# A change to a kernel

A Trainium2 kernel in Tile. Each change is traced through the code before it is run; then its result is given, and at the end why.

## The inputs

From the reference program:

~~~python
D_MODEL = 1024
BATCH = 1
SEQ = 1024
DEPTH = 1
MIX_WIDTH = D_MODEL
GMLP_WIDTH = MIX_WIDTH // 2
RWKV_WIDTH = MIX_WIDTH - GMLP_WIDTH
HEAD_DIM = 64
GMLP_HEADS = GMLP_WIDTH // HEAD_DIM
RWKV_HEADS = RWKV_WIDTH // HEAD_DIM
CHUNK = 128
DECAY_LORA = 32
ICLR_LORA = 32
GATE_LORA = 96
RWKV_PROJ = 3 * RWKV_WIDTH + DECAY_LORA + ICLR_LORA + GATE_LORA
IN_WIDTH = 2 * GMLP_WIDTH + RWKV_PROJ
N_GROUPS = 4
EXPERTS_PER_GROUP = 8
N_EXPERTS = N_GROUPS * EXPERTS_PER_GROUP
TOP_K = 2
EXPERT_HIDDEN = 512
MOE_BLOCK = 128
RMS_EPS = 1e-6
LN_EPS = 1e-5
GN_EPS = 64e-5
kernel_name = "hybrid_gmlp_rwkv7_hmoe_block"
~~~

The reference program's inputs, by name, type and shape:

~~~text
x: float32 [1, 1024, 1024]
c: float32 [1, 1024]
ada_w: float32 [1, 1024, 6144]
ada_b: float32 [1, 6144]
norm1_g: float32 [1, 1024]
w_in: float32 [1, 1024, 2720]
gmlp_ln_w: float32 [1, 512]
gmlp_ln_b: float32 [1, 512]
gmlp_ws: float32 [1, 8, 128, 128]
gmlp_bs: float32 [1, 8, 128]
rwkv_mu: float32 [1, 1696]
rwkv_w0: float32 [1, 512]
rwkv_w2: float32 [1, 32, 512]
rwkv_a0: float32 [1, 512]
rwkv_a2: float32 [1, 32, 512]
rwkv_g2: float32 [1, 96, 512]
rwkv_k_k: float32 [1, 512]
rwkv_k_a: float32 [1, 512]
rwkv_r_k: float32 [1, 8, 64]
rwkv_gn_w: float32 [1, 512]
rwkv_gn_b: float32 [1, 512]
w_out: float32 [1, 1024, 1024]
norm2_g: float32 [1, 1024]
router_group_w: float32 [1, 1024, 4]
router_group_b: float32 [1, 4]
router_expert_w: float32 [1, 1024, 32]
router_expert_b: float32 [1, 32]
moe_w_gate: float32 [1, 32, 1024, 512]
moe_w_up: float32 [1, 32, 1024, 512]
moe_w_down: float32 [1, 32, 512, 1024]
final_norm_g: float32 [1024]
~~~

## The kernel

This version passes the check below. Parts that the changes do not touch are left out, as marked.

~~~python
import math
from contextlib import ExitStack
import concourse.bass as bass
import concourse.tile as tile
from concourse import mybir
from concourse.masks import make_identity
from concourse._compat import with_exitstack
F32 = mybir.dt.float32
F32R = mybir.dt.float32r
I32 = mybir.dt.int32
AF = mybir.ActivationFunctionType
OP = mybir.AluOpType
AX = mybir.AxisListType
PSUM = bass.MemoryType.PSUM
DRAM = bass.MemoryType.DRAM
P = 128
D = 1024
S = 1024
KT = D // P
NT = S // P
GW = 512
HD = 64
C = 64
NC_ = S // C
NEXP = 32
NG = 4
EPG = 8
GATE = 96
FH = 512
CAP = 1024
KAPPA = math.exp(-0.5)
RMS_EPS = 1e-6
LN_EPS = 1e-5
GN_EPS = 64e-5
W_GR, W_SOLVE, W_CH = 1.0, 14.0, 0.8
@with_exitstack
def hybrid_block(ctx, tc, a, out, dbg=None):
# ... lines 38 to 40 left out
    const = ctx.enter_context(tc.tile_pool(name="const", bufs=1))
    dram = ctx.enter_context(tc.tile_pool(name="dram", bufs=1, space=DRAM))
    psmm = ctx.enter_context(tc.tile_pool(name="psmm", bufs=2, space=PSUM))
    pst = ctx.enter_context(tc.tile_pool(name="pst", bufs=2, space=PSUM))
    psc = ctx.enter_context(tc.tile_pool(name="psc", bufs=3, space=PSUM))
    psy = ctx.enter_context(tc.tile_pool(name="psy", bufs=1, space=PSUM))
    h2d = dram.tile([S + P, D], F32, name="h2d")
    accd = dram.tile([S + P, D], F32, name="accd")
    yd = [dram.tile([P, KT, S // 2], F32, name=f"yd{i}") for i in range(2)]
    xTd = dram.tile([P, KT, S // 2], F32, name="xTd")
    modd = dram.tile([4, D], F32, name="modd")
    tabd = dram.tile([NEXP * CAP, 2], I32, name="tabd")
    def mm512():
        return psmm.tile([P, 512], F32, name="mm")
    def c512():
        return psc.tile([P, 512], F32, name="pch")
    def t512():
        return pst.tile([P, 512], F32, name="tt")
    ident = const.tile([P, P], F32, name="ident")
    make_identity(nc, ident)
    ones = const.tile([P, P], F32, name="ones")
    nc.vector.memset(ones, 1.0)
    one11 = ones[0:1, 0:1]
    bones = const.tile([P, P], F32, name="bones")
# ... lines 65 to 67 left out
    hones = const.tile([P, 2], F32, name="hones")
# ... lines 69 to 71 left out
    sel = const.tile([P, 4], F32, name="sel")
# ... lines 73 to 75 left out
    up = const.tile([P, P], F32, name="up")
    nc.gpsimd.affine_select(out=up, in_=ones, pattern=[[1, P]], compare_op=OP.is_ge, fill=0.0,
                            base=0, channel_multiplier=-1)
    ups = const.tile([P, P], F32, name="ups")
    nc.gpsimd.affine_select(out=ups, in_=ones, pattern=[[1, P]], compare_op=OP.is_gt, fill=0.0,
                            base=0, channel_multiplier=-1)
    gmask = const.tile([P, P], F32, name="gmask")
# ... lines 83 to 86 left out
    ccol = const.tile([P, 8], F32, name="ccol")
    with tc.tile_pool(name="cr", bufs=1, side="right") as cr:
        crow = cr.tile([8, P], F32, name="crow")
# ... lines 90 to 93 left out
    VN = [("norm1_g", 8), ("rwkv_k_k", 4), ("rwkv_k_a", 4), ("rwkv_r_k", 4),
          ("rwkv_w0", 4), ("rwkv_a0", 4), ("rwkv_gn_w", 4), ("rwkv_gn_b", 4), ("gmlp_ln_w", 4), ("gmlp_ln_b", 4), ("mu", 12)]
    nrow = sum(n for _, n in VN) + 2
    vcol = const.tile([P, nrow], F32, name="vcol")
    vo = {}
    def col(name, i=0):
        j = vo[name] + i
        return vcol[:, j:j + 1]
    nhalf = const.tile([P, 16], F32, name="nhalf")
    nc.vector.memset(nhalf, -0.5)
    omm = const.tile([P, 14], F32, name="omm")
    negkk = const.tile([P, 4], F32, name="negkk")
    omka = const.tile([P, 4], F32, name="omka")
    def rsqrt_small(dst, src, scale, eps, n):
        nc.vector.tensor_scalar(dst, src, scale, eps, op0=OP.mult, op1=OP.add)
        nc.gpsimd.tensor_tensor(dst, dst, nhalf[:, :n], op=OP.pow)
    LW = const.tile([P, GW], F32, name="LW")
    LG = const.tile([GATE, GW], F32, name="LG")
    def small_loads():
        with tc.tile_pool(name="vr", bufs=1) as vr:
            rows = vr.tile([nrow, P], F32, name="rows")
# ... lines 115 to 136 left out
    A1 = const.tile([P, KT], F32, name="A1")
    sh1 = const.tile([P, KT], F32, name="sh1")
    R0 = 2 * GW
    HS = S // 2
    left, right = ExitStack(), ExitStack()
    hp = right.enter_context(tc.tile_pool(name="hp", side="right", bufs=1))
    wpool = right.enter_context(tc.tile_pool(name="wp", side="right", bufs=2))
    gp = right.enter_context(tc.tile_pool(name="gp", side="right", bufs=1))
    xp = right.enter_context(tc.tile_pool(name="xp", side="right", bufs=2))
    def ada_load(s, k, pool, bufs):
        aw = pool.tile([P, D], F32, name="aw", bufs=bufs)
        nc.sync.dma_start(aw, a["ada_w"][k * P:(k + 1) * P, s * D:(s + 1) * D])
        return aw
    def ada_section(s, pool, bufs, ahead=2):
        pm = psy.tile([P, 512], F32, name="py")
# ... lines 152 to 160 left out
        ab = pool.tile([P, 256], F32, name="ab", bufs=1)
        nc.scalar.dma_start(ab[0:P:32, :], a["ada_b"][:, s * D:(s + 1) * D].rearrange("o (j f) -> (o j) f", j=4))
        mr = pool.tile([P, 256], F32, name="mr", bufs=1)
# ... lines 164 to 172 left out
    def mod_cols(s, mr):
        pc = t512()
        for k in range(KT):
            nc.tensor.matmul(pc[:, k:k + 1], mr[:, (k % 2) * P:(k % 2) * P + P], sel[:, k // 2:k // 2 + 1],
                             start=True, stop=True)
        if s == 0:
            nc.vector.tensor_copy(sh1, pc[:, 0:8])
        else:
            nc.vector.scalar_tensor_tensor(A1, pc[:, 0:8], 1.0, vcol[:, vo["norm1_g"]:vo["norm1_g"] + 8],
                                           op0=OP.add, op1=OP.mult)
    def split(hi, lo, raw):
        nc.scalar.activation(hi, raw, AF.Copy)
        nc.vector.tensor_sub(lo, raw, hi.bitcast(F32))
    class Stream:
        def __init__(self):
            self.jobs, self.raws, self.parts = [], {}, {}
            self.nl = self.ns = 0
            self.eng = nc.gpsimd
        def add(self, src, fn, room=None):
            self.jobs.append((src, fn, room))
        def load(self, upto):
            while self.nl < min(upto, len(self.jobs)):
                src = self.jobs[self.nl][0]
                raw = wpool.tile([P, 512], F32, name="wraw", bufs=3)[:, 0:src.shape[1] * src.shape[2]]
                nc.sync.dma_start(raw.rearrange("p (k f) -> p k f", k=src.shape[1]), src)
                self.raws[self.nl] = raw
                self.nl += 1
        def split(self, upto):
            while self.ns < min(upto, len(self.jobs)):
                nk, n = self.jobs[self.ns][0].shape[1:]
                hi = wpool.tile([P, 512], F32R, name="whi", bufs=3)[:, 0:nk * n]
                lo = wpool.tile([P, 512], F32R, name="wlo", bufs=3)[:, 0:nk * n]
                raw = self.raws.pop(self.ns)
                nc.scalar.activation(hi, raw, AF.Copy)
                self.eng.tensor_tensor(lo, raw, hi.bitcast(F32), op=OP.subtract)
                self.parts[self.ns] = tuple(x_.rearrange("p (k f) -> p k f", k=nk) for x_ in (hi, lo))
                self.ns += 1
        def use(self, i):
            self.load(i + 3)
            self.split(i + 2)
            return self.jobs[i][1](*self.parts.pop(i))
    stream = Stream()
    def norm_x(xt):
        ss = xp.tile([P, 2], F32, name="ss", bufs=4)
        for i in range(2):
            nc.scalar.activation(mm512(), xt[:, i * 512:(i + 1) * 512], AF.Square, accum_out=ss[:, i:i + 1])
        nc.vector.tensor_add(ss[:, 0:1], ss[:, 0:1], ss[:, 1:2])
        rsqrt_small(ss[:, 0:1], ss[:, 0:1], 1.0 / D, RMS_EPS, 1)
        nc.vector.tensor_scalar(xt, xt, ss[:, 0:1], None, op0=OP.mult)
    def modulate(dst, src, k, eng):
        if eng is nc.scalar:
            nc.scalar.activation(dst, src, AF.Identity, bias=sh1[:, k:k + 1], scale=A1[:, k:k + 1])
        else:
            nc.vector.tensor_scalar(dst, src, A1[:, k:k + 1], sh1[:, k:k + 1], op0=OP.mult, op1=OP.add)
    H, Z, V = {}, {}, {}
    def new_h(hf):
        H[hf] = (hp.tile([P, KT, HS], F32R, name="hh"), hp.tile([P, KT, HS], F32R, name="hl"))
        return H[hf]
    def x_transposes():
        def load(t):
            xt = xp.tile([P, D], F32, name="aw", bufs=2)
            nc.sync.dma_start(xt, xv[4 + t])
            return xt
        xt = load(0)
        yield
        for t in range(4):
            norm_x(xt)
            yield
            xo = xp.tile([P, D], F32, name="aw", bufs=2).rearrange("p (k t) -> p k t", k=KT)
# ... lines 242 to 251 left out
    def make_h(hf):
        hh, hl = new_h(hf)
        for k in range(0, KT, 2):
            xk = xp.tile([P, D], F32, name="aw", bufs=2).rearrange("p (k t) -> p k t", k=2)
            nc.sync.dma_start(xk, xTd[:, k:k + 2, :])
            h_rows(hh, hl, xk, k, 2)
            yield 0.5
    def h_rows(hh, hl, xk, k0, n):
        for k in range(n):
            modulate(hh[:, k0 + k, :], xk[:, k, :], k0 + k, nc.scalar)
            modulate(xk[:, k, :], xk[:, k, :], k0 + k, nc.vector)
            nc.vector.tensor_sub(hl[:, k0 + k, :], xk[:, k, :], hh[:, k0 + k, :].bitcast(F32))
    def proj_jobs(hf, c0, done, m=P, room=None):
        box = {}
        def half(q, whi, wlo):
# ... lines 267 to 269 left out
            for kk in range(4):
                k = 4 * q + kk
                for j, (w_, h_) in enumerate(((whi, hh), (whi, hl), (wlo, hh))):
                    nc.tensor.matmul(box["ps"][0:m], w_[:, kk, :], h_[:, k, :], start=(k == 0 and j == 0),
                                     stop=(k == KT - 1 and j == 2))
                yield 0.65
            if q == 1:
                r_ = done(box["ps"])
                if r_ is not None:
                    yield from r_
        for q in range(2):
            stream.add(w_in[:, 4 * q:4 * q + 4, c0:c0 + m], lambda hi, lo, q=q: half(q, hi, lo),
                       room if q == 0 else None)
    carry = const.tile([P, 14], F32, name="carry")
    nc.gpsimd.memset(carry, 0.0)
    Sbd = []
    def shift_mix(ps, mi, out_t, rows=slice(0, P)):
        mz = ep.tile([P, HS + 1], F32, name="mz", bufs=1)
        mu_c = vcol[:, vo["mu"] + mi:vo["mu"] + mi + 1]
        nc.gpsimd.tensor_copy(mz[rows, 0:1], carry[rows, mi:mi + 1])
        nc.scalar.activation(mz[rows, 1:HS + 1], ps[rows], AF.Copy, scale=mu_c[rows])
        nc.vector.scalar_tensor_tensor(out_t[rows], ps[rows], omm[rows, mi:mi + 1], mz[rows, 0:HS],
                                       op0=OP.mult, op1=OP.add)
        nc.gpsimd.tensor_copy(carry[rows, mi:mi + 1], mz[rows, HS:HS + 1])
    def e2(tag="e2", bufs=6):
        return ep.tile([P, HS], F32, name=tag, bufs=bufs)
    def lora_jobs(hf):
        o = 64 * hf
        def doneA(ps):
            shift_mix(ps, 12, LZ, rows=slice(o, o + 64))
            nc.scalar.activation(LZ[o:o + 32, :], LZ[o:o + 32, :], AF.Tanh)
            if hf == 0:
                nc.gpsimd.tensor_copy(carry[64:128, 12:13], carry[0:64, 12:13])
        def doneB(ps):
            Z[hf, "G"] = zg = rp.tile([GATE, HS], F32, name="zg", bufs=2)
            shift_mix(ps, 13, zg, rows=slice(0, GATE))
            nc.scalar.activation(zg, zg, AF.Sigmoid)
        proj_jobs(hf, R0 + 1536 - o, doneA, 64 + o)
        proj_jobs(hf, R0 + 1600, doneB, GATE)
    live = [0]
    def rkv_jobs(hf, ct):
        for i in range(3):
            def done(ps, i=i):
                live[0] += 1
                zt = ep.tile([P, HS], F32, name="zv" if i == 2 else "zrk", bufs=4)
                shift_mix(ps, 4 * i + ct, zt)
                Z[hf, ct, i] = zt
            proj_jobs(hf, R0 + 512 * i + ct * P, done, room=lambda: live[0] < 6)
    def store_y(hf, k, src):
        nc.gpsimd.dma_start(yd[hf][:, k, :], src)
    U = {}
    def unit_prelude(hf, cp):
        cts = (2 * cp, 2 * cp + 1)
        X = U[hf, cp] = {"v": []}
        AR = X["AR"] = [rp.tile([P, 8, 2, C], F32, name="AR", bufs=4) for _ in cts]
        yb = X["yb"] = [rp.tile([P, HS], F32, name="yb", bufs=4) for _ in cts]
        nsq = X["nsq"] = rp.tile([P, 32], F32, name="nsq", bufs=2)
        PC = X["PC"] = rp.tile([P, 2, 8], F32, name="PC", bufs=2)
# ... lines 328 to 331 left out
        for l, ct in enumerate(cts):
            cs = slice(ct * P, (ct + 1) * P)
            while (hf, ct, 2) not in Z:
                yield (hf, ct, 2)
            r_, k_, v_ = [Z.pop((hf, ct, i)) for i in range(3)]
# ... lines 337 to 351 left out
            Pi = ep.tile([P, 8, C + 1], F32, name="Pi", bufs=1)
# ... lines 353 to 365 left out
            kb = ep.tile([P, 8, 2, C], F32, name="kb", bufs=2)
# ... lines 367 to 385 left out
    def group_norm(hf, cp, X, py, w):
        cts = (2 * cp, 2 * cp + 1)
        yn = ec.tile([P, 8, HD], F32, name="yn", bufs=1)
        nc.scalar.activation(yn, py.rearrange("p a l (h d) -> p (a l h) d", h=2), AF.Copy)
        st = ec.tile([P, 8, 6], F32, name="gst", bufs=2)
        mv = ec.tile([P, 8, 2], F32, name="gmv", bufs=2)
        rv = ec.tile([P, 8], F32, name="grv", bufs=2)
# ... lines 393 to 412 left out
        for l, ct in enumerate(cts):
            cs = slice(ct * P, (ct + 1) * P)
            yt = ec.tile([P, 256], F32, name="yt", bufs=2)
# ... lines 416 to 424 left out
    def rwkv_unit(hf, cp):
        cts = (2 * cp, 2 * cp + 1)
        X = U.pop((hf, cp))
        AR, kbs, nsq, PC = X["AR"], X["kb"], X["nsq"], X["PC"]
        VU = rp.tile([P, 8, 256], F32, name="VU")
        KB = [rp.tile([P, 8, P], F32, name="KB", bufs=2) for _ in cts]
        GM = rp.tile([P, 32, P], F32, name="GM")
# ... lines 432 to 467 left out
        AY = ec.tile([P, 32, 32], F32, name="AY", bufs=1)
        Tq = ec.tile([64, 32, 32], F32, name="Tq", bufs=1)
        tmp = ec.tile([64, 256], F32, name="tmpq", bufs=1)
# ... lines 471 to 507 left out
        def akv(c):
            pr = c512()
            for l, h, r, o in heads:
                nc.tensor.matmul(pr[64:128, o], GM[0:64, l * 16 + 2 * c + h, 0:64], VU[0:64, c, o], start=(l + h == 0),
                                 stop=(c + hf == 0), skip_group_check=True)
            return pr
        pr = akv(0)
        py = None
        for c in range(8):
# ... lines 517 to 524 left out
            R = ec.tile([P, 256], F32, name="R", bufs=2)
            nc.vector.tensor_copy(R[64:128, :], pr[64:128, 0:256])
            if c % 4 == 0:
                py = psy.tile([P, 512], F32, name="py").rearrange("p (a l f) -> p a l f", a=2, l=2)
            t0 = (c % 2) * 64
            if not first:
                for l, h, r, o in heads:
                    nc.tensor.matmul(py[t0:t0 + 64, (c % 4) // 2, l, r], AR[l][:, c, 1, :], S_old[l][:, r],
                                     start=(c % 4 < 2 and l + h == 0), stop=False, skip_group_check=True)
            yield W_CH
            pu = c512()
# ... lines 536 to 541 left out
            if cg < NC_ - 1:
                pS = c512()
                for l, h, r, o in heads:
                    nc.tensor.matmul(pS[r, o], KB[l][:, c, r], VU[:, c, o], start=True, stop=True)
                for l, h, r, o in heads:
                    if first:
                        nc.vector.tensor_copy(S_new[l][r, r], pS[r, o])
                    else:
                        nc.vector.scalar_tensor_tensor(S_new[l][r, r], S_old[l][r, r], PC[r, l, c:c + 1], pS[r, o],
                                                       op0=OP.mult, op1=OP.add)
            for l, h, r, o in heads:
                nc.tensor.matmul(py[t0:t0 + 64, (c % 4) // 2, l, r], GM[:, l * 16 + 2 * c + h, 64:128], VU[:, c, o],
                                 start=(first and l + h == 0), stop=True, skip_group_check=True)
            if c % 4 == 3:
                bg.append(group_norm(hf, cp, X, py, c // 4))
                next(bg[-1])
            yield W_CH
    O = {}
    Mrun = const.tile([P, NEXP], F32, name="Mrun")
    ebase = const.tile([P, NEXP], F32, name="ebase")
    desc = const.tile([P, EPG], F32, name="desc")
    tokid = const.tile([P, NT], I32, name="tokid")
    tokp1 = const.tile([P, NT], F32, name="tokp1")
    def outproj_setup():
        op = O["op"] = right.enter_context(tc.tile_pool(name="op", bufs=1, side="right"))
        nc.vector.memset(Mrun, 0.0)
        nc.gpsimd.iota(ebase, pattern=[[CAP, NEXP]], base=0, channel_multiplier=0, allow_small_or_imprecise_dtypes=True)
        nc.gpsimd.iota(desc, pattern=[[-1, EPG]], base=EPG, channel_multiplier=0, allow_small_or_imprecise_dtypes=True)
        nc.gpsimd.iota(tokid, pattern=[[P, NT]], base=0, channel_multiplier=1)
        nc.gpsimd.iota(tokp1, pattern=[[P, NT]], base=1, channel_multiplier=1, allow_small_or_imprecise_dtypes=True)
        slotno = O["slotno"] = op.tile([P, P], F32, name="slotno")
        nc.gpsimd.iota(slotno, pattern=[[1, P]], base=0, channel_multiplier=0, allow_small_or_imprecise_dtypes=True)
        for nm, shape in (("gate1", [P, D]), ("A2", [P, D]), ("sh2", [P, D]), ("RW", [P, KT, NG + NEXP]), ("RB", [P, NG + NEXP])):
            O[nm] = op.tile(shape, F32, name=nm)
        nc.gpsimd.dma_start(O["RW"][:, :, 0:NG], a["router_group_w"].rearrange("(p k) f -> p k f", k=KT))
        nc.gpsimd.dma_start(O["RW"][:, :, NG:], a["router_expert_w"].rearrange("(p k) f -> p k f", k=KT))
        nc.gpsimd.dma_start(O["RB"][:, 0:NG], a["router_group_b"].to_broadcast([P, NG]))
        nc.gpsimd.dma_start(O["RB"][:, NG:], a["router_expert_b"].to_broadcast([P, NEXP]))
        n2g = op.tile([P, D], F32, name="x1", bufs=4)
        nc.gpsimd.dma_start(n2g, a["norm2_g"].to_broadcast([P, D]))
        for i_, nm in enumerate(("gate1", "sh2", "A2")):
            nc.gpsimd.dma_start(O[nm], modd[i_:i_ + 1, :].to_broadcast([P, D]))
        nc.vector.scalar_tensor_tensor(O["A2"], O["A2"], 1.0, n2g, op0=OP.add, op1=OP.mult)
    wov = a["w_out"].rearrange("(k p) f -> p k f", p=P)
    def y_split(t, yh, yl, yr):
        nc.scalar.dma_start(yr, yd[t // 4][:, :, (t % 4) * P:(t % 4 + 1) * P])
        nc.scalar.activation(yh, yr, AF.Copy)
        nc.vector.tensor_sub(yl, yr, yh.bitcast(F32))
    def outproj_a():
        op = O["op"]
        yh, yl = new_h("y")
        x1s = []
        for t in range(4):
            ts_ = slice(t * P, (t + 1) * P)
            y_split(t, yh[:, :, ts_], yl[:, :, ts_], xp.tile([P, D], F32, name="aw", bufs=2).rearrange("p (k t) -> p k t", k=KT))
            x1 = op.tile([P, D], F32, name="x1", bufs=4)
            nc.scalar.dma_start(x1, xv[t])
            x1s.append(x1)
            yield 0.5
        box = {}
        def part(cg, q, wh, wl):
            if q == 0:
                box["pz"] = [mm512() for _ in range(2)]
            pz = box["pz"]
            cs = slice(cg * 256, cg * 256 + 256)
            for t in range(4):
                ts_ = slice(t * P, (t + 1) * P)
                o = pz[t // 2][:, (t % 2) * 256:(t % 2) * 256 + 256]
                for kk in range(2):
                    k = 2 * q + kk
                    for j, (h_, w_) in enumerate(((yh, wh), (yh, wl), (yl, wh))):
                        nc.tensor.matmul(o, h_[:, k, ts_], w_[:, kk, :], start=(t % 2 == 0 and k == 0 and j == 0),
                                         stop=(k == KT - 1 and j == 2), skip_group_check=True)
                yield 0.65
            if q < 3:
                return
            gy = op.tile([P, 4, 256], F32, name="gy")
            for i in range(2):
                nc.vector.tensor_tensor(gy[:, 2 * i:2 * i + 2, :], pz[i].rearrange("p (t f) -> p t f", t=2),
                                        O["gate1"][:, cs].unsqueeze(1).to_broadcast([P, 2, 256]), op=OP.mult)
            for t in range(4):
                nc.gpsimd.tensor_tensor(x1s[t][:, cs], x1s[t][:, cs], gy[:, t, :], op=OP.add)
            yield 0.1
        n0 = len(stream.jobs)
        for cg in range(4):
            for q in range(4):
                stream.add(wov[:, 2 * q:2 * q + 2, cg * 256:(cg + 1) * 256], lambda hi, lo, cg=cg, q=q: part(cg, q, hi, lo))
        for i in range(n0, len(stream.jobs)):
            yield from stream.use(i)
        O["x1"] = x1s
    def outproj_b():
        op, ow = O["op"], O["ow"]
        O["tab"] = psy.tile([P, 512], F32, name="py")[:, 0:2 * NEXP]
        yh, yl = new_h("y2")
        for t in range(4):
            ts_ = slice(t * P, (t + 1) * P)
            y_split(4 + t, yh[:, :, ts_], yl[:, :, ts_], xp.tile([P, D], F32, name="aw", bufs=2).rearrange("p (k t) -> p k t", k=KT))
        n0 = len(stream.jobs)
        box = {}
        def part(pair, nh, k, wh, wl):
            if k == 0:
                box["po"] = [mm512() for _ in range(2)]
                if nh == 0:
                    box["x1"] = []
                    box["ss"] = [T([P, 2], "ss2") for _ in range(2)]
                    for i in range(2):
                        x1 = op.tile([P, D], F32, name="x1", bufs=4)
                        nc.scalar.dma_start(x1, xv[4 + 2 * pair + i])
                        box["x1"].append(x1)
            for i in range(2):
                ts_ = slice((2 * pair + i) * P, (2 * pair + i + 1) * P)
                for j, (y_, w_) in enumerate(((yh, wh), (yh, wl), (yl, wh))):
                    nc.tensor.matmul(box["po"][i], y_[:, k, ts_], w_[:, 0, :], start=(k == 0 and j == 0),
                                     stop=(k == KT - 1 and j == 2))
                yield 0.65
            if k < KT - 1:
                return
            ns = slice(nh * 512, nh * 512 + 512)
            gy = op.tile([P, 4, 256], F32, name="gy")
            for i in range(2):
                g_ = gy[:, 2 * i:2 * i + 2, :].rearrange("p a f -> p (a f)")
                nc.vector.tensor_tensor(g_, box["po"][i], O["gate1"][:, ns], op=OP.mult)
                nc.vector.tensor_tensor(box["x1"][i][:, ns], box["x1"][i][:, ns], g_, op=OP.add)
                nc.scalar.activation(g_, box["x1"][i][:, ns], AF.Square, accum_out=box["ss"][i][:, nh:nh + 1])
            yield 0.1
        for pair in range(2):
            for nh in range(2):
                for k in range(KT):
                    stream.add(wov[:, k:k + 1, nh * 512:(nh + 1) * 512],
                               lambda hi, lo, pair=pair, nh=nh, k=k: part(pair, nh, k, hi, lo))
        def tail(t, x1, ss=None):
            h2 = ow.tile([P, D], F32, name="h2", bufs=4)
            second_norm(t, x1, h2, ss)
            for _ in range(6):
                yield
            L = yield from logits(h2, xp.tile([P, D], F32, name="aw", bufs=2))
            yield
            route(t, L)
        stream.eng = nc.vector
        queue = [tail(t, x1) for t, x1 in enumerate(O["x1"])]
        active = []
        def advance():
            if queue and len(active) < 3:
                active.append(queue.pop(0))
            for g in list(active):
                if next(g, "end") == "end":
                    active.remove(g)
        for i in range(n0, len(stream.jobs)):
            advance()
            if (i - n0) % 4 == 3:
                O["extra"]()
            yield from stream.use(i)
            if (i - n0) % 16 == 15:
                queue += [tail(4 + 2 * ((i - n0) // 16) + i_, box["x1"][i_], box["ss"][i_]) for i_ in range(2)]
        while queue or active:
            advance()
    def T(shape, nm, dt=F32):
        return O["op"].tile(shape, dt, name=nm, bufs=2)
    def second_norm(t, x1, h2, ss=None):
        ts_ = slice(t * P, (t + 1) * P)
        tmp = O["ow"].tile([P, D], F32, name="h2n", bufs=1)
        s2 = T([P, 1], "s2")
        if ss is None:
            nc.scalar.activation(tmp, x1, AF.Square, accum_out=s2)
        else:
            nc.vector.tensor_add(s2, ss[:, 0:1], ss[:, 1:2])
        r2 = T([P, 1], "r2")
        rsqrt_small(r2, s2, 1.0 / D, RMS_EPS, 1)
        nc.vector.scalar_tensor_tensor(tmp, x1, r2, O["A2"], op0=OP.mult, op1=OP.mult)
        perm = lambda v: v.rearrange("t (p k) -> t p k", k=KT)
        nc.vector.tensor_tensor(h2.rearrange("t (k p) -> t p k", k=KT), perm(tmp), perm(O["sh2"]), op=OP.add)
        nc.sync.dma_start(h2d[ts_, :], h2)
        nc.sync.dma_start(accd[ts_, :], x1)
    def logits(h2, h2T):
        h2T = h2T.rearrange("p (k t) -> p k t", k=KT)
        for g in range(2):
            pt = t512()
            for i in range(4):
                k = 4 * g + i
                nc.tensor.transpose(pt[:, i * P:(i + 1) * P], h2[:, k * P:(k + 1) * P], ident)
            nc.scalar.activation(h2T[:, 4 * g:4 * g + 4, :].rearrange("p k t -> p (k t)"), pt, AF.Copy)
        yield
        pl = t512()
        for k in range(KT):
            nc.tensor.matmul(pl[:, 0:NG + NEXP], h2T[:, k, :], O["RW"][:, k, :], start=(k == 0), stop=(k == KT - 1))
        L = T([P, NG + NEXP], "L")
        nc.vector.tensor_tensor(L, pl[:, 0:NG + NEXP], O["RB"], op=OP.add)
        return L
    ents = const.tile([P, NT, 2, 2], I32, name="ents")
    slis = const.tile([P, NT, 2], I32, name="slis")
    scatters = []
    def route(t, L):
        def first_max(xin, n, nm):
            m_ = T([P, 1], nm + "m")
            nc.vector.tensor_reduce(m_, xin, axis=AX.X, op=OP.max)
            q_ = T([P, n], nm + "q")
            nc.vector.scalar_tensor_tensor(q_, xin, m_, desc[:, EPG - n:EPG], op0=OP.is_equal, op1=OP.mult)
            b_ = T([P, 1], nm + "b")
            nc.vector.tensor_reduce(b_, q_, axis=AX.X, op=OP.max)
            nc.vector.tensor_scalar(q_, q_, b_, None, op0=OP.is_equal)
            return m_, q_
        gm, og = first_max(L[:, 0:NG], NG, "g")
        se = T([P, NG, EPG], "se")
        nc.vector.tensor_tensor(se, L[:, NG:].rearrange("p (g e) -> p g e", g=NG),
                                og.unsqueeze(2).to_broadcast([P, NG, EPG]), op=OP.mult)
        sl = T([P, EPG], "sl")
        nc.vector.tensor_reduce(sl, se.rearrange("p g e -> p e g"), axis=AX.X, op=OP.add)
        m1, o1 = first_max(sl, EPG, "a")
        s2l = T([P, EPG], "s2l")
        nc.vector.scalar_tensor_tensor(s2l, o1, -1e30, sl, op0=OP.mult, op1=OP.add)
        m2, o2 = first_max(s2l, EPG, "c")
        M = T([P, 2, NG, EPG], "M")
        for j, o_ in enumerate((o1, o2)):
            nc.vector.tensor_tensor(M[:, j], og.unsqueeze(2).to_broadcast([P, NG, EPG]),
                                    o_.unsqueeze(1).to_broadcast([P, NG, EPG]), op=OP.mult)
        M = M.rearrange("p j g e -> p j (g e)")
        Mc = T([P, NEXP], "Mc")
        nc.vector.tensor_add(Mc, M[:, 0], M[:, 1])
        pp = t512()
        nc.tensor.matmul(pp[:, 0:NEXP], ups, Mc, start=True, stop=False)
        nc.tensor.matmul(pp[:, 0:NEXP], ones, Mrun, start=False, stop=True)
        nc.vector.tensor_add(Mrun, Mrun, Mc)
        ngm = T([P, 1], "ngm")
        nc.vector.tensor_scalar(ngm, gm, -1.0, None, op0=OP.mult)
        eg = T([P, NG], "eg")
        sg = T([P, 1], "sg")
        nc.scalar.activation(eg, L[:, 0:NG], AF.Exp, bias=ngm, accum_out=sg)
        nm1 = T([P, 1], "nm1")
        nc.vector.tensor_scalar(nm1, m1, -1.0, None, op0=OP.mult)
        e2_ = T([P, 1], "e2_")
        nc.scalar.activation(e2_, m2, AF.Exp, bias=nm1)
        rk = T([P, 2], "rk")
        oh = O["ow"].tile([P, 2, P], F32, name="oh", bufs=2)
        for j in range(2):
            jk = T([P, NEXP], "jk")
            nc.vector.scalar_tensor_tensor(jk, M[:, j], 1.0, pp[:, 0:NEXP], op0=OP.mult, op1=OP.mult,
                                           accum_out=rk[:, j:j + 1])
            nc.vector.tensor_scalar(oh[:, j], O["slotno"], rk[:, j:j + 1], None, op0=OP.is_equal)
        val = O["ow"].tile([P, 2, 2, NEXP], F32, name="val", bufs=2)
        nc.vector.tensor_scalar(val[:, :, 0, :], M, tokp1[:, t:t + 1], None, op0=OP.mult)
        den = T([P, 1], "den")
        nc.vector.scalar_tensor_tensor(den, e2_, 1.0, sg, op0=OP.add, op1=OP.mult)
        ent = ents[:, t]
        entf = ent.bitcast(F32)
        nc.vector.reciprocal(entf[:, 0, 1:2], den)
        nc.vector.tensor_tensor(entf[:, 1, 1:2], entf[:, 0, 1:2], e2_, op=OP.mult)
        nc.vector.tensor_tensor(val[:, :, 1, :], M, entf[:, :, 1:2].to_broadcast([P, 2, NEXP]), op=OP.mult)
        for j in range(2):
            nc.tensor.matmul(O["tab"], oh[:, j], val[:, j].rearrange("p a e -> p (a e)"), start=(t + j == 0),
                             stop=(t == NT - 1 and j == 1), skip_group_check=True)
        nc.vector.tensor_copy(ent[:, :, 0], tokid[:, t:t + 1].to_broadcast([P, 2]))
        slf = T([P, 2], "slf")
        for j in range(2):
            jk = T([P, NEXP], "jk")
            nc.vector.scalar_tensor_tensor(jk, M[:, j], 1.0, ebase, op0=OP.mult, op1=OP.mult, accum_out=slf[:, j:j + 1])
        sli = slis[:, t]
        nc.vector.tensor_tensor(sli, slf, rk, op=OP.add)
        for j in range(2):
            scatters.append(lambda j=j: nc.gpsimd.indirect_dma_start(
                out=tabd, out_offset=bass.IndirectOffsetOnAxis(ap=sli[:, j:j + 1], axis=0), in_=ent[:, j, :], in_offset=None))
    WT = gp.tile([P, 8, P], F32, name="WT")
    bsb = gp.tile([P, 4, P], F32, name="bsb")
    def gmlp_consts():
        for h in range(8):
            nc.scalar.dma_start(bsb[64 * (h % 2):64 * (h % 2) + 64, h // 2, :], a["gmlp_bs"][h:h + 1, :].to_broadcast([64, P]))
        for g in range(2):
            pt = mm512()
            wr = xp.tile([P, D], F32, name="aw", bufs=2)[:, 0:512].rearrange("p (h s) -> p h s", h=4)
            nc.scalar.dma_start(wr, a["gmlp_ws"][4 * g:4 * g + 4].rearrange("h t s -> t h s"))
            for i in range(4):
                nc.tensor.transpose(pt[:, i * P:(i + 1) * P], wr[:, i, :], ident)
            nc.vector.tensor_tensor(WT[:, 4 * g:4 * g + 4, :], pt.rearrange("p (a f) -> p a f", a=4),
                                    up.unsqueeze(1).to_broadcast([P, 4, P]), op=OP.mult)
            yield 0.5
        pt = mm512()
        for h in range(8):
            nc.tensor.matmul(pt[64 * (h % 2):64 * (h % 2) + 64, (h // 2) * P:(h // 2 + 1) * P], ones[:, 0:64], WT[:, h, :],
                             start=True, stop=True)
        for i in range(4):
            nc.vector.scalar_tensor_tensor(bsb[:, i, :], pt[:, i * P:(i + 1) * P], col("gmlp_ln_b", i), bsb[:, i, :],
                                           op0=OP.mult, op1=OP.add)
    def v_jobs(hf):
        box = {}
        def part(cg, q, wh, wl):
            hh, hl = H[hf]
            if q == 0:
                box["pz"] = [mm512() for _ in range(2)]
                if cg == 0:
                    V[hf] = gp.tile([P, 4, GW], F32, name="v")
            pz, v = box["pz"], V[hf]
            for t in range(4):
                ts_ = slice(t * P, (t + 1) * P)
                o = pz[t // 2][:, (t % 2) * 256:(t % 2) * 256 + 256]
                for kk in range(2):
                    k = 2 * q + kk
                    for j, (h_, w_) in enumerate(((hh, wh), (hh, wl), (hl, wh))):
                        nc.tensor.matmul(o, h_[:, k, ts_], w_[:, kk, :], start=(t % 2 == 0 and k == 0 and j == 0),
                                         stop=(k == KT - 1 and j == 2), skip_group_check=True)
                yield 0.65
            if q < 3:
                return
            for t in range(4):
                nc.scalar.activation(v[:, t, cg * 256:(cg + 1) * 256], pz[t // 2][:, (t % 2) * 256:(t % 2) * 256 + 256],
                                     AF.Gelu_apprx_tanh)
            if cg == 0:
                return
            for t in range(4):
                st = gp.tile([P, 6], F32, name="lst", bufs=2)
                mv = gp.tile([P, 2], F32, name="lmv", bufs=2)
                rv = gp.tile([P, 1], F32, name="lrv", bufs=2)
                nc.vector.bn_stats(st, v[:, t, :])
                nc.vector.bn_aggr(mv, st)
                rsqrt_small(rv, mv[:, 1:2], 1.0, LN_EPS, 1)
                nc.vector.tensor_scalar(v[:, t, :], v[:, t, :], mv[:, 0:1], rv, op0=OP.subtract, op1=OP.mult)
        for cg in range(2):
            for q in range(4):
                stream.add(w_in[:, 2 * q:2 * q + 2, GW + cg * 256:GW + (cg + 1) * 256],
                           lambda hi, lo, cg=cg, q=q: part(cg, q, hi, lo))
    def u_jobs(hf):
        for i in range(4):
            def done(ps, i=i):
                v = V[hf]
                u = gp.tile([P, HS], F32, name="u", bufs=1)
                nc.scalar.activation(u, ps, AF.Gelu_apprx_tanh)
                px = mm512()
                for t in range(4):
                    for hh_ in range(2):
                        h = 2 * i + hh_
                        nc.tensor.matmul(px[64 * hh_:64 * hh_ + 64, t * P:(t + 1) * P], v[:, t, h * HD:(h + 1) * HD],
                                         WT[:, h, :], start=True, stop=True)
                    yield 0.3
                mx = gp.tile([P, 4, P], F32, name="mx", bufs=1)
                nc.vector.scalar_tensor_tensor(mx, px.rearrange("p (a f) -> p a f", a=4), col("gmlp_ln_w", i),
                                               bsb[:, i, :].unsqueeze(1).to_broadcast([P, 4, P]), op0=OP.mult, op1=OP.add)
                nc.gpsimd.tensor_tensor(u, u, mx.rearrange("p a f -> p (a f)"), op=OP.mult)
                store_y(hf, i, u)
            proj_jobs(hf, i * P, done)
    with tc.tile_pool(name="xs", bufs=1, side="right") as xs:
        xT = xs.tile([P, KT, HS], F32, name="xT")
        secs = [ada_section(sec, xs, 10, 8) for sec in range(2)]
        next(secs[0])
        small_loads()
        for t in range(4):
            xt = xs.tile([P, D], F32, name="xt", bufs=4)
            nc.scalar.dma_start(xt, xv[t])
            norm_x(xt)
            for g in range(2):
                pt = c512()
                for i in range(4):
                    k = 4 * g + i
                    nc.tensor.transpose(pt[:, i * P:(i + 1) * P], xt[:, k * P:(k + 1) * P], ident)
                nc.scalar.activation(xT[:, 4 * g:4 * g + 4, t * P:(t + 1) * P], pt.rearrange("p (k t) -> p k t", k=4), AF.Copy)
            for _ in range(2):
                next(secs[0], None)
        for s_ in secs:
            for _ in s_:
                pass
        tabi = xs.tile([P, 256, 2], I32, name="tabi")
        nc.gpsimd.memset(tabi, 0)
        nc.gpsimd.iota(tabi.rearrange("p (a b) c -> p a b c", a=2)[:, :, :, 0], pattern=[[0, 2], [1, P]], base=S,
                       channel_multiplier=0)
        nc.gpsimd.dma_start(tabd.rearrange("(p n) c -> p n c", p=P), tabi)
        zt_ = xs.tile([P, D], F32, name="zt_")
        nc.gpsimd.memset(zt_, 0.0)
        nc.gpsimd.dma_start(h2d[S:S + P, :], zt_)
        nc.gpsimd.dma_start(accd[S:S + P, :], zt_)
        hh, hl = new_h(0)
        h_rows(hh, hl, xT, 0, KT)
    rp = left.enter_context(tc.tile_pool(name="rp", bufs=1))
    ec = left.enter_context(tc.tile_pool(name="ec", bufs=1))
    ep_ = tc.tile_pool(name="ep", bufs=2, side="right")
    ep = ep_.__enter__()
    LZ = rp.tile([P, HS], F32, name="LZ")
    pong = [rp.tile([P, P], F32, name=f"Sp{l}") for l in range(2)]
    Sbd = [[pong[ct % 2], rp.tile([P, P], F32, name=f"Sbd{ct}")] for ct in range(4)]
# ... lines 917 to 919 left out
    def at_mark(fn):
        marks.append((len(stream.jobs), fn))
    for hf in range(2):
        if hf:
            at_mark(lambda: make_h(1))
        lora_jobs(hf)
        for ct in range(4):
            rkv_jobs(hf, ct)
            if ct == 1 and hf == 0:
                at_mark(gmlp_consts)
        v_jobs(hf)
        u_jobs(hf)
    def filler():
        xts = x_transposes()
        for i, (_, _, room) in enumerate(stream.jobs):
            if i >= 16:
                next(xts, None)
            for m, fn in marks:
                if m == i:
                    yield from fn()
            while room is not None and not room():
                yield None
            yield from stream.use(i)
        while not late:
            yield None
        ep_.__exit__(None, None, None)
        outproj_setup()
        yield from outproj_a()
        while "ow" not in O:
            yield None
        yield from outproj_b()
    late = []
    fill = filler()
    bg = []
    def step_bg(pre):
        for g in list(bg):
            if next(g, "end") == "end":
                bg.remove(g)
        if pre is not None:
            next(pre, None)
    def finish(pre):
        for key in pre:
            while key is not None and key not in Z:
                assert next(fill) is not None
    def drive(main, X, pre):
        credit = 0.0
        for w in main:
            credit += w
            while credit > 0:
                f = next(fill, None)
                if f is None:
                    break
                credit -= f
            step_bg(pre if "bg" in X else None)
        if pre is not None:
            finish(pre)
    units = [(hf, cp) for hf in range(2) for cp in range(2)]
    finish(unit_prelude(0, 0))
    for i, (hf, cp) in enumerate(units):
        drive(rwkv_unit(hf, cp), U[hf, cp], unit_prelude(*units[i + 1]) if i < 3 else None)
    while bg:
        next(fill, None)
        step_bg(None)
    left.close()
    mraw_ = tc.tile_pool(name="mraw", bufs=7)
    mraw = mraw_.__enter__()
# ... lines 986 to 988 left out
    def load_raw(src):
        raw = mraw.tile([P, 2048], F32, name="mraw")
        nc.sync.dma_start(raw.rearrange("p (k f) -> p k f", k=src.shape[1]), src)
        return raw
    gu_chunks = lambda gv, uv: [v[:, 4 * q:4 * q + 4, :] for q in range(2) for v in (gv, uv)]
    d_chunks = lambda dv: [dv[:, 2 * q:2 * q + 2, :] for q in range(2)]
    early = []
    first = gu_chunks(gview[0], uview[0]) + gu_chunks(gview[1], uview[1])[:3]
    O["extra"] = lambda: early.append(load_raw(first[len(early)])) if len(early) < len(first) else None
    ow_ = tc.tile_pool(name="ow", bufs=1)
    O["ow"] = ow_.__enter__()
    for n, _ in enumerate(fill):
        pass
    ow_.__exit__(None, None, None)
    right.close()
    dsp = ctx.enter_context(tc.tile_pool(name="dsp", bufs=1, side="right"))
    gate2 = dsp.tile([P, D], F32, name="gate2")
    nc.scalar.dma_start(gate2, modd[3:4, :].to_broadcast([P, D]))
    fing = dsp.tile([P, D], F32, name="fing")
    nc.scalar.dma_start(fing, a["final_norm_g"].to_broadcast([P, D]))
    mx_ = ExitStack()
    mhp = mx_.enter_context(tc.tile_pool(name="mhi", bufs=10))
    mlp = mx_.enter_context(tc.tile_pool(name="mlo", bufs=10))
    mxp = mx_.enter_context(tc.tile_pool(name="mx", bufs=2))
    class Expert:
        def __init__(self, ix, wt):
            self.ix, self.wt = ix, wt
        def gather(self):
            self.xg = mxp.tile([P, D], F32, name="xg")
            nc.gpsimd.indirect_dma_start(out=self.xg, out_offset=None, in_=h2d,
                                         in_offset=bass.IndirectOffsetOnAxis(ap=self.ix, axis=0))
        def operand(self):
            self.xh = mxp.tile([P, KT, P], F32R, name="xh")
            self.xl = mxp.tile([P, KT, P], F32R, name="xl")
            for g in range(2):
                pt = t512()
                for i in range(4):
                    k = 4 * g + i
                    nc.tensor.transpose(pt[:, i * P:(i + 1) * P], self.xg[:, k * P:(k + 1) * P], ident)
                gs = slice(4 * g, 4 * g + 4)
                p3 = pt.rearrange("p (k t) -> p k t", k=4)
                nc.scalar.activation(self.xh[:, gs, :], p3, AF.Copy)
                nc.vector.tensor_sub(self.xl[:, gs, :], p3, self.xh[:, gs, :].bitcast(F32))
        def gate_up(self, wq):
            ps = [mm512(), mm512()]
            for q in range(2):
                for n in range(4):
                    i = n // 2
                    wh, wl = (w_.rearrange("p (k f) -> p k f", k=2) for w_ in wq.get())
                    for kk in range(2):
                        k = 4 * q + 2 * (n % 2) + kk
                        for j, (x_, w_) in enumerate(((self.xh, wh), (self.xh, wl), (self.xl, wh))):
                            nc.tensor.matmul(ps[i], x_[:, k, :], w_[:, kk, :], start=(k == 0 and j == 0),
                                             stop=(k == KT - 1 and j == 2))
            self.sg = mxp.tile([P, FH], F32, name="sg_")
            nc.scalar.activation(self.sg, ps[0], AF.Silu)
            sp = mxp.tile([P, FH], F32, name="sp_")
# ... lines 1046 to 1048 left out
        def act(self):
            pt = t512()
            for i in range(4):
                nc.tensor.transpose(pt[:, i * P:(i + 1) * P], self.sg[:, i * P:(i + 1) * P], ident)
            self.ah = mxp.tile([P, 4, P], F32R, name="ah")
            self.al = mxp.tile([P, 4, P], F32R, name="al")
            p3 = pt.rearrange("p (k t) -> p k t", k=4)
            nc.scalar.activation(self.ah, p3, AF.Copy)
            nc.vector.tensor_sub(self.al, p3, self.ah.bitcast(F32))
        def down(self, wq):
            po = [c512(), c512()]
            for k in range(4):
                wh, wl = wq.get()
                for nh in range(2):
                    ns = slice(nh * 512, nh * 512 + 512)
                    for j, (x_, w_) in enumerate(((self.ah, wh), (self.ah, wl), (self.al, wh))):
                        nc.tensor.matmul(po[nh], x_[:, k, :], w_[:, ns], start=(k == 0 and j == 0),
                                         stop=(k == 3 and j == 2))
            yo = mxp.tile([P, D], F32, name="yo")
            for nh in range(2):
# ... lines 1069 to 1072 left out
    class Weights:
        def __init__(self, chunks, raws=(), ahead=6):
            self.chunks, self.raws, self.parts, self.ahead = chunks, list(raws), [], ahead
            self.ns = self.nu = 0
        def prepare(self, ahead):
            while self.ns < min(self.nu + ahead, 2 * len(self.chunks)):
                c = self.ns // 2
                while len(self.raws) < min(c + 6, len(self.chunks)):
                    self.raws.append(load_raw(self.chunks[len(self.raws)]))
                src = self.raws[c][:, (self.ns % 2) * 1024:(self.ns % 2) * 1024 + 1024]
                hi = mhp.tile([P, 1024], F32R, name="mhi")
                nc.scalar.activation(hi, src, AF.Copy)
                lo = mlp.tile([P, 1024], F32R, name="mlo")
# ... lines 1086 to 1091 left out
        def get(self):
            self.prepare(self.ahead)
            self.nu += 1
            return self.parts[self.nu - 1]
    dyn = lambda v, i: v[bass.ds(i, 1)].rearrange("e p k f -> (e p) k f")
    at = lambda v, e: v[e] if isinstance(e, int) else dyn(v, e)
    wq = Weights(gu_chunks(gview[0], uview[0]) + gu_chunks(gview[1], uview[1]), early)
    idx = dsp.tile([P, NEXP], I32, name="idx")
    wgt = dsp.tile([P, NEXP], F32, name="wgt")
    OVM = 15
    ovt = dsp.tile([1, 3, OVM], I32, name="ovt")
    novt = dsp.tile([1, 1], I32, name="novt")
    padno = dsp.tile([P, 1], F32, name="padno")
    nc.gpsimd.iota(padno, pattern=[[0, 1]], base=S + 1, channel_multiplier=1, allow_small_or_imprecise_dtypes=True)
    with tc.tile_pool(name="tp", bufs=1) as tp:
        pad = tp.tile([P, NEXP], F32, name="pad")
# ... lines 1108 to 1116 left out
        cnt = tp.tile([1, NEXP], F32, name="cnt")
        nc.vector.tensor_copy(cnt, pc[0:1, 0:NEXP])
        thr = tp.tile([1, NEXP, 7], F32, name="thr")
        nc.gpsimd.iota(thr, pattern=[[0, NEXP], [P, 7]], base=P, channel_multiplier=0, allow_small_or_imprecise_dtypes=True)
        nc.vector.tensor_tensor(thr, cnt.unsqueeze(2).to_broadcast([1, NEXP, 7]), thr, op=OP.is_gt)
        nb = tp.tile([1, NEXP], F32, name="nb")
        nc.vector.tensor_reduce(nb, thr, axis=AX.X, op=OP.add)
        en = tp.tile([1, NEXP], F32, name="en")
        nc.vector.tensor_tensor_scan(en, ones[0:1, 0:NEXP], nb, 0.0, op0=OP.mult, op1=OP.add)
        ii = tp.tile([1, OVM, NEXP], F32, name="ii")
        nc.gpsimd.iota(ii, pattern=[[1, OVM], [0, NEXP]], base=0, channel_multiplier=0, allow_small_or_imprecise_dtypes=True)
        le = tp.tile([1, OVM, NEXP], F32, name="le")
        nc.vector.tensor_tensor(le, en.unsqueeze(1).to_broadcast([1, OVM, NEXP]), ii, op=OP.is_le)
        ov = tp.tile([1, 3, OVM], F32, name="ov")
# ... lines 1131 to 1141 left out
    def further(i, eng):
        ei = nc.values_load(ovt[0:1, 0, i], min_val=0, max_val=NEXP - 1)
        bi = nc.values_load(ovt[0:1, 2, i], min_val=0, max_val=NEXP * 8 - 1)
        te = mxp.tile([P, 2], I32, name="te")
        eng.dma_start(te, tabd.rearrange("(b s) c -> b s c", s=P)[bass.ds(bi, 1)].rearrange("b s c -> (b s) c"))
        return ei, Expert(te[:, 0:1], te.bitcast(F32)[:, 1:2])
    for e in range(1, NEXP):
        if e > 1:
# ... lines 1150 to 1152 left out
    for e in range(NEXP + 1):
        b = blocks[e]
        b.gate_up(wq)
        if e + 2 < len(blocks):
            blocks[e + 2].gather()
        if scatters:
            scatters.pop(0)()
        elif len(blocks) == NEXP:
            ei0, last = further(slice(0, 1), nc.scalar)
            blocks.append(last)
# ... lines 1163 to 1180 left out
    with tc.tile_pool(name="fp", bufs=3) as fp:
        for t in range(NT):
            ts_ = slice(t * P, (t + 1) * P)
            xt = fp.tile([P, D], F32, name="xf")
            nc.sync.dma_start(xt, accd[ts_, :])
            jk = fp.tile([P, D], F32, name="jkf")
            s2 = fp.tile([P, 1], F32, name="s2f")
            nc.scalar.activation(jk, xt, AF.Square, accum_out=s2)
            r2 = fp.tile([P, 1], F32, name="r2f")
# ... lines 1190 to 1192 left out
_INS = ['x', 'c', 'ada_w', 'ada_b', 'norm1_g', 'w_in', 'gmlp_ln_w', 'gmlp_ln_b', 'gmlp_ws', 'gmlp_bs',
# ... lines 1194 to 1196 left out
_SHAPES = {'x': (1024, 1024), 'gmlp_ws': (8, 128, 128), 'gmlp_bs': (8, 128), 'ada_w': (1024, 6144),
# ... lines 1198 to 1201 left out
def kernel(**inputs):
    import numpy as _np
    import concourse.bacc as _bacc
    import concourse.tile as _tile
    from concourse import mybir as _mybir
    from concourse.bass_utils import run_bass_kernel_spmd as _run
    nc = _bacc.Bacc("TRN2", target_bir_lowering=False, num_devices=1)
    arrays, args = {}, {}
    for name in _INS:
# ... lines 1211 to 1213 left out
        args[name] = nc.dram_tensor(f"in_{name}_dram", v.shape, _mybir.dt.from_np(v.dtype), kind="ExternalInput").ap()
    o = nc.dram_tensor("out_0_dram", (S, D), _mybir.dt.float32, kind="ExternalOutput").ap()
    with _tile.TileContext(nc) as tc:
        hybrid_block(tc, args, o)
    r = _run(nc, [arrays], core_ids=[0])
    return r.results[0]["out_0_dram"].reshape(1, S, D)
~~~

## The check

Each version is built for the chip and then run in the instruction-level simulator with its race detector on. The run must end, and the outputs must be finite and agree with the reference within bounds. A version can fail by a data race, a semaphore race, a deadlock, NaN or inf, wrong values, a read of memory that it has not written, or a refusal by the build. The simulator fills memory that was never written with NaN and refuses most reads of bytes that still belong to an earlier tile. Tile gives a tile its slot at its first write; tiles of one tag take their slots in the order in which the code first writes them, while other ready work may be reordered; a deadlock over slots is found when the kernel is built. The race detector takes semaphore waits and drains, with what follows from them, as order. Queue order serves between TensorE's matmuls and transposes, except in the row-tile case below; on another engine it does not order a compute instruction's write after an earlier compute instruction's read, whatever the distance. It also counts as data races, when nothing orders them, two engines on one PSUM bank and 32-partition quadrant, reads included; two matmuls from different row tiles of one tiling mode into one bank and quadrant; and two Pool instructions in which different Q7 cores both read or both write the same 16 partitions, the cores being counted from each operand's start partition. A wait on an engine's compute instruction covers its earlier compute instructions. Most reads of SBUF or PSUM bytes last written under another tensor's name are refused, padding included.

## Change 1, to the kernel above

~~~diff
--- before.py
+++ after.py
@@ -681,7 +681,7 @@
         queue = [tail(t, x1) for t, x1 in enumerate(O["x1"])]
         active = []
         def advance():
-            if queue and len(active) < 3:
+            while queue and len(active) < 4:
                 active.append(queue.pop(0))
             for g in list(active):
                 if next(g, "end") == "end":
@@ -696,7 +696,7 @@
         while queue or active:
             advance()
     def T(shape, nm, dt=F32):
-        return O["op"].tile(shape, dt, name=nm, bufs=2)
+        return O["op"].tile(shape, dt, name=nm, bufs=4)
     def second_norm(t, x1, h2, ss=None):
         ts_ = slice(t * P, (t + 1) * P)
         tmp = O["ow"].tile([P, D], F32, name="h2n", bufs=1)
@@ -771,7 +771,7 @@
         e2_ = T([P, 1], "e2_")
         nc.scalar.activation(e2_, m2, AF.Exp, bias=nm1)
         rk = T([P, 2], "rk")
-        oh = O["ow"].tile([P, 2, P], F32, name="oh", bufs=2)
+        oh = O["ow"].tile([P, 2, P], F32, name="oh", bufs=3)
         for j in range(2):
             jk = T([P, NEXP], "jk")
             nc.vector.scalar_tensor_tensor(jk, M[:, j], 1.0, pp[:, 0:NEXP], op0=OP.mult, op1=OP.mult,
~~~

### Trace

1. The hunks.
 - `advance()`: `if ... < 3` becomes `while ... < 4`. One call can now admit four tails. Each tail touches `h2` (4 bufs), `h2n` (1), `aw` in `xp` (2), `tt` in `pst` (2 PSUM slots), the `T` tags and `O["tab"]`.
 - `T`: `bufs` goes from 2 to 4 for every small tag in `op`.
 - `oh`: `bufs` goes from 2 to 3 in `ow`, 1024 bytes per partition per slot.

2. Space, since growth lands in SBUF.
 - One copy of the `T` tags, padded to 32 bytes, is about 1504 bytes, so two more copies add 3008. `oh` adds 1024, making 4032 in all.
 - Printed tiles live in `outproj_b` before the change: `hp` 32768, `wp` 18432, `gp` 18624, `xp` 8320, `op` 37600, `const` 8384, `ow` 23552, `mraw` 57344. The sum is 205024.
 - The new sum is 209056, against about 212992 usable (the Trainium skill's SBUF page: roughly 208 KiB on trn2).
 - It fits by about 3,800 bytes on the printed lines. Tiles in the left-out lines of `x_transposes` and `ada_section` could add to this and are not guessed at.

3. Admission, run by hand. `queue` starts with four tails from `O["x1"]`.
 - Before: call 0 admits tail 0, call 1 tail 1, call 2 tail 2, so tails sit one step apart.
 - After: call 0 admits tails 0 to 3, and the `for g in list(active)` loop steps all four in each call. They remain in lockstep.

4. First step of each tail: `h2` allocation and `second_norm`.
 - Four `h2` tiles take the four slots.
 - `h2n` has one slot, but each tail writes it and last reads it (`perm(tmp)`) inside one `next`, so tail 1's write waits only on instructions already emitted.
 - The `x1` tiles of pair 0 reuse slots whose readers, the second norms, were emitted at call 0. The `accd` stores read them there too. These slots close.

5. Steps up to the logits. The first `next` stops at the first of the six yields, and calls 1 to 5 consume the other five. At call 6 every tail runs `logits(h2, xp.tile([P, D], F32, name="aw", bufs=2))` up to the bare `yield`.
 - Emitted in call 6, in order: tail 0 transposes into two `tt` tiles, with ACT copies into `h2T`; then the same for tails 1, 2 and 3.
 - The readers, `nc.tensor.matmul(pl[:, 0:NG + NEXP], h2T[:, k, :], ...)`, are emitted only in call 7, for tail 0 first.

6. Slots of `aw` at call 6. Does tail 2 find a free one?
 - The earlier `y_split` tiles under this tag are fully read by `nc.vector.tensor_sub(yl, yr, ...)`, so they release.
 - Tail 0's `h2T` takes one slot and tail 1's the other. Tail 2's first write, the ACT copy `nc.scalar.activation(h2T[:, 4 * g:...], pt, AF.Copy)`, needs tail 0's tile released.
 - That release needs tail 0's eight `pl` matmuls, later in the code. By itself this might be resolved if the scheduler could bring those matmuls forward, so the place they write must be examined.

7. Slots of `tt` (`pst`, `bufs=2`). `pl = t512()` shares the tag with `pt`.
 - First-write order under the tag: tail 0 pt, pt; tail 1 pt, pt; tail 2 pt, pt; tail 3 pt, pt; then tail 0's `pl`.
 - Tails 0 and 1 drain, because their ACT copies have `aw` slots.
 - Tail 2's two `pt` tiles take both `tt` slots. Each releases only after its ACT copy, which is held for an `aw` slot.
 - Tail 3's `pt` tiles wait for those slots, and tail 0's `pl` is behind them in the tag's order.
 - Cycle: tail 2's copy waits for tail 0's `h2T` release; that waits for tail 0's `pl` matmuls; those wait for a `tt` slot; that waits for tail 2's copy. Reordering other ready work does not break it, because tiles of one tag are first written in code order.

8. Did the old stagger avoid this? Tail 0's transposes came at call 6. At call 7 tail 0 ran `pl` first in the loop, then tail 1 its transposes. Each `h2T` had its reader emitted before a third was asked for, so the cycle belongs to the lockstep alone.

9. Remaining places.
 - Larger `T` and `oh` rings only loosen waits, and `val` with two slots is written and read inside one `route`.
 - `Mrun` and `O["tab"]` are still updated in tail order 0, 1, 2, 3, so `start=(t + j == 0)` remains first.

10. Weighing. The space sum is close yet fits as far as printed lines show. The slot cycle over `aw` and `tt` is met on every schedule, since the four tails start together unconditionally. The forecast is a deadlock over slots, expected when the kernel is built.

Verdict before the run: it deadlocks (chance of passing: 4 in 100).

### Result

The version deadlocked.

~~~text
DeadlockException: Deadlock detected!
Tile mraw_7930 (needed by I-7931, InstDMACopy from kernel.py::991) is waiting for a slot of tag 'mraw' (without tag= or offset=, a tile's tag is its name) of pool 'mraw' (bufs=7); all of that tag's slots are held by mraw_6643, mraw_6789, mraw_7124, mraw_7174, mraw_7261, mraw_7359, mraw_7556.
Tile aw_6707 (needed by I-6713, InstActivation from kernel.py::722) is waiting for a slot of tag 'aw' (without tag= or offset=, a tile's tag is its name) of pool 'xp' (bufs=2); all of that tag's slots are held by aw_6681, aw_6694.
Tile tt_6721 (needed by I-6722, InstMatmult from kernel.py::721) is waiting for a slot of tag 'tt' (without tag= or offset=, a tile's tag is its name) of pool 'pst' (bufs=2); all of that tag's slots are held by tt_6708, tt_6714.
Tile h2_7628 (needed by I-7636, InstTensorTensor from kernel.py::712) is waiting for a slot of tag 'h2' (without tag= or offset=, a tile's tag is its name) of pool 'ow' (bufs=4); all of that tag's slots are held by h2_6580, h2_7195, h2_7206, h2_7617.
If the tiles on a line above must be live at the same time, raise bufs= for their tag or give some of them another tag.
  line 1216, in kernel: with _tile.TileContext(nc) as tc:
~~~

## Trying a fix

Step 7 found this cycle: `aw_6681` and `aw_6694` are the `h2T` tiles of tails 0 and 1, `aw_6707` is tail 2's, `tt_6708` and `tt_6714` its `pt` tiles, `tt_6721` tail 3's. A repair must emit tail 0's `pl` before tail 2's transposes.

~~~diff
--- before.py
+++ after.py
@@ -673,5 +673,5 @@
             h2 = ow.tile([P, D], F32, name="h2", bufs=4)
             second_norm(t, x1, h2, ss)
-            for _ in range(6):
+            for _ in range(6 + t % 4):
                 yield
             L = yield from logits(h2, xp.tile([P, D], F32, name="aw", bufs=2))
~~~

All four tails still enter and emit their second norms in call 0, but reach `logits` in calls 6, 7, 8 and 9. Tail 0's `pl` comes in call 7, so tail 2 finds an `aw` slot in call 8. Four `L` slots suffice, and tail 3 ends before tails 4 and 5 enter in call 16. The patch adds no bytes; the remaining risk is the narrow SBUF margin or a race in the new schedule. Chance of passing: 88 in 100.

The patched version passed the check.

The run confirms that spacing the tails breaks the ring within the same SBUF space; it does not test the delay of tails 6 and 7 alone, and the patched version was not run on a chip. The patch cures the fault but gives up the lockstep after the second norms. "A repair must emit" is too strong: `pl = c512()` would take `pl` out of the `tt` order, another way that was left untried.

## Why change 1 failed

The rule that decides the case is the check's own: tiles of one tag are first written in code order. A read that would free a slot can therefore be held back when the tile it writes stands later under a second, full tag.

Before the change, `if queue and len(active) < 3:` admitted one tail per call. That kept each tail's `pl` ahead of the next tail's transposes.

On a chip. The build stops while the instructions are being ordered, so no program exists and nothing reaches a chip.

The trace in hindsight. Steps 5 to 7 decided it and hold. Step 2's conclusion that the growth fits is borne out by the patched version, which keeps `T` at `bufs=4` and `oh` at `bufs=3`; the exact full total rests on left-out lines and was not needed. Step 8's account of the stagger is borne out too: the patched version admits all four tails in one call and spaces only their later steps.

To carry over. When a change lets several generators start in one call, list per tag the tiles that are written before their last reader is emitted, and compare that count with the tag's slots, following rings that pass through a second tag.
